# A change to a kernel

A Trainium2 kernel in raw Bass. Each change is traced through the code before it is run; then its result is given, and at the end why.

## The inputs

From the reference program:

~~~python
D_MODEL = 2048
BATCH = 1
SEQ = 256
DEPTH = 1
CHUNK = 64
LN_EPS = 1e-5
D_LRU = 1024
N_LRU_BLOCKS = 8
LRU_BLOCK = D_LRU // N_LRU_BLOCKS
CONV_W = 4
LRU_C = 8.0
N_HEADS = 8
HEAD_DIM = 128
D_ATT = N_HEADS * HEAD_DIM
N_IDX_HEADS = 16
IDX_DIM = 64
TOPK_MAX = 256
Q_BLOCK = 128
ROPE_THETA = 500000.0
ROT_ATT = HEAD_DIM // 4
ROT_IDX = IDX_DIM // 4
D_MIX = D_LRU + D_ATT
IN_SPLITS = (D_LRU, D_LRU, D_ATT, D_ATT, D_ATT, N_IDX_HEADS * IDX_DIM, IDX_DIM, N_IDX_HEADS)
D_IN = sum(IN_SPLITS)
PEER_HEADS = 8
N_KEYS = 128
N_EXPERTS = N_KEYS * N_KEYS
PEER_KEY_DIM = 256
PEER_TOPK = 16
TOK_BLOCK = 128
DEEPNORM_ALPHA = (2.0 * DEPTH) ** 0.25
DEEPNORM_BETA = (8.0 * DEPTH) ** -0.25
kernel_name = "hybrid_rglru_dsa_peer_deepnorm_adaln"
~~~

The reference program's inputs, by name, type and shape:

~~~text
x: float32 [1, 256, 2048]
c: float32 [1, 2048]
positions: int32 [1, 256]
w_ada: float32 [1, 2048, 12288]
b_ada: float32 [1, 12288]
w_in: float32 [1, 2048, 6224]
conv_w: float32 [1, 4, 1024]
conv_b: float32 [1, 1024]
w_rg_a: float32 [1, 8, 128, 128]
b_rg_a: float32 [1, 1024]
w_rg_x: float32 [1, 8, 128, 128]
b_rg_x: float32 [1, 1024]
lru_lambda: float32 [1, 1024]
k_idx_g: float32 [1, 64]
w_out: float32 [1, 2048, 2048]
ln1_g: float32 [1, 2048]
ln1_b: float32 [1, 2048]
w_pq: float32 [1, 2048, 2048]
peer_sub_keys: float32 [1, 8, 2, 128, 128]
peer_u: float32 [1, 16384, 2048]
peer_v: float32 [1, 16384, 2048]
ln2_g: float32 [1, 2048]
ln2_b: float32 [1, 2048]
~~~

## The kernel

This version passes the check below. Parts that the changes do not touch are left out, as marked.

~~~python
from contextlib import ExitStack
import numpy as np
import concourse.bass as bass
from concourse import mybir
ALU = mybir.AluOpType
ACT = mybir.ActivationFunctionType
AX = mybir.AxisListType
F32 = mybir.dt.float32
I32 = mybir.dt.int32
U32 = mybir.dt.uint32
P = 128
SEQ = 256
TB = SEQ // P
D = 2048
KT = D // P
D_LRU = 1024
NLT = D_LRU // P
CONV_W = 4
NH, HD = 8, 128
NI, ID = 16, 64
# ... lines 21 to 34 left out
PIECE_K = 4
NPIECE = KT // PIECE_K
CW = 512
RING = 3
ARING = 4
NGR = 8
NPAIR = 4
LO, HI = 0, 1
SH1, SC1, GT1, SH2, SC2, GT2 = range(6)
# ... lines 44 to 64 stand in the diff
JOBS += [("pq", 0, "act"), ("sc", 0, "act")]
for _c in range(1, 4):
    JOBS += [("pq", _c, "act"), ("sc", _c, "act")]
JOB_AT = {(kind, i): n for n, (kind, i, _) in enumerate(JOBS)}
JOB_ENG = [e for _, _, e in JOBS]
BC_SEEN = [i for k, i, _ in JOBS if k == "bc"]
PAR_C, PAR_BADA = 0, KT
PAR_CW, PAR_CB, PAR_BA, PAR_BX, PAR_LAM = 112, 144, 152, 160, 168
# ... lines 73 to 75 left out
class Steps:
    def __init__(self, eng, sem):
        self.eng, self.sem, self.n = eng, sem, 0
# ... lines 79 to 87 left out
    def seq(self, ins):
        self.mark(ins)
        self.settle()
# ... lines 91 to 95 left out
def build_layer(nc, x, c, positions, w_ada, b_ada, w_in, conv_w, conv_b, w_rg_a, b_rg_a, w_rg_x, b_rg_x,
                lru_lambda, k_idx_g, w_out, ln1_g, ln1_b, w_pq, peer_sub_keys, peer_u, peer_v, ln2_g, ln2_b, out):
    ctx = ExitStack()
    with ctx:
        def sb(name, shape, dt=F32):
            return ctx.enter_context(nc.sbuf_tensor(name, shape, dt))
        def sem(name):
            return ctx.enter_context(nc.semaphore(name))
        arena = sb("arena", [P, 64 * 256])
        ring = arena[:, 0:RING * PIECE_K * CW].rearrange("p (s k n) -> p s k n", s=RING, k=PIECE_K)
        A0 = RING * PIECE_K * CW
        A1 = A0 + ARING * PIECE_K * CW
        aring = arena[:, A0:A1].rearrange("p (s k n) -> p s k n", s=ARING, k=PIECE_K)
        partial = arena[:, A1:A1 + 4 * CW].rearrange("p (a c n) -> p a c n", a=2, c=2)
        gathered = arena[:, :].rearrange("p (s d) -> p s d", s=NGR)
        xres = sb("xres", [P, TB, D])
        uT = sb("uT", [P, KT, SEQ])
# ... lines 113 to 118 left out
        work = [lru[:, 32 + i * D:32 + (i + 1) * D] for i in range(5)]
# ... lines 120 to 126 left out
        BC_GT1, BC_G, BC_B, BC_SC2, BC_SH2 = range(5)
# ... lines 128 to 130 left out
        bc = work + [concatT[:, NLT:KT, :].rearrange("p n t -> p (n t)")]
        subkT = concatT[:, 0:NLT, :].rearrange("p n (a t) -> p (n a) t", a=2)
        sm = sb("sm", [P, 2, 1024])
# ... lines 134 to 139 left out
        stage = small[:, 512:768].rearrange("p (a n) -> p a n", a=2)
        ident = sb("ident", [P, P])
# ... lines 142 to 147 stand in the diff
        mod = sb("mod", [P, 6 * KT])
        pos_i = sb("pos_i", [P, TB], I32)
# ... lines 150 to 157 left out
        st2 = sb("st2", [P, TB, 4, 6])
        mv = sb("mv", [P, TB, 2])
        rstd = sb("rstd", [P, TB])
# ... lines 161 to 185 left out
        def scores_of(u):
            return sm[:, u, :] if u < 2 else work[1][:, 0:1024]
        piece_landed = [sem(f"piece_landed{i}") for i in range(RING)]
# ... lines 189 to 194 stand in the diff
        x_landed = [sem(f"x_landed{i}") for i in range(TB)]
        params_landed = sem("params_landed")
# ... lines 197 to 207 left out
        var_ready = sem("var_ready")
        std_ready = sem("std_ready")
        z_ready = sem("z_ready")
        zt_scaled = sem("zt_scaled")
        sT_ready = sem("sT_ready")
# ... lines 213 to 218 left out
        qk_roped = sem("qk_roped")
# ... lines 220 to 228 left out
        z2_ready = sem("z2_ready")
        u2_ready = sem("u2_ready")
# ... lines 231 to 243 left out
        out_ready = sem("out_ready")
        SRC = {"qi": (w_in, COL_QI), "q": (w_in, COL_Q), "k": (w_in, COL_Q + 1024), "v": (w_in, COL_Q + 2048),
# ... lines 246 to 251 stand in the diff
            eng.wait_ge(psum_full, JOB_AT[name] + 1)
        def await_taken(eng, name):
            n = JOB_AT[name]
            eng.wait_ge(psum_freed[JOB_ENG[n]], JOB_ENG[0:n + 1].count(JOB_ENG[n]))
        block = ctx.enter_context(nc.Block())
        @block.sync
        def _(sp_):
            for b in range(TB):
                sp_.dma_start(xres[:, b, :], x[0, b * P:(b + 1) * P, :]).then_inc(x_landed[b], 16)
            n = 0
# ... lines 262 to 275 stand in the diff
                sp_.dma_start(out[0, b * P:(b + 1) * P, :], xres[:, b, :]).then_inc(out_landed, 16)
            sp_.wait_ge(out_landed, 16 * TB)
        @block.gpsimd
        def _(pool):
# ... lines 280 to 287 stand in the diff
                    ada_landed[n % ARING], 16)
            for n in range(ARING):
# ... lines 290 to 292 left out
            g.memset(ones[:, :], 1.0).then_inc(consts_ready, 1)
# ... lines 294 to 298 left out
                g.memset(freq[:, RA + j:RA + j + 1], f).then_inc(consts_ready, 1)
            steps.settle()
# ... lines 301 to 309 stand in the diff
            for b in range(TB):
                with pool.Fori(0, PH // 2) as r:
                    for par in range(2):
# ... lines 313 to 323 left out
        def _(act):
            s = nc.scalar
            steps = Steps(act, act_step)
            def free(ins):
                ins.then_inc(psum_freed["act"], 1)
            def row(v, n):
                return v.rearrange("l (r p) -> (l r) p", p=P)[0:n]
            act.dma_start(paramA[PAR_C:PAR_C + KT, :], c.rearrange("l (r p) -> (l r) p", p=P)).then_inc(c_landed, 16)
            act.dma_start(paramA[PAR_BADA:PAR_BADA + 96, :], row(b_ada, 96)).then_inc(c_landed, 16)
            act.dma_start(paramB[0:32, :], conv_w[0].rearrange("j (n p) -> (j n) p", p=P)).then_inc(params_landed, 16)
            for i, v in enumerate((conv_b, b_rg_a, b_rg_x, lru_lambda)):
                act.dma_start(paramB[32 + 8 * i:40 + 8 * i, :], row(v, 8)).then_inc(params_landed, 16)
# ... lines 336 to 341 left out
            await_taken(act, ("par", 0))
            s.activation(sT[:, :], parT[:, PAR_C:PAR_C + KT], ACT.Silu).then_inc(sT_ready, 1)
# ... lines 344 to 354 stand in the diff
            act.wait_ge(lam_exp, 1)
            s.activation(sp[:, 1, :], sp[:, 0, :], ACT.Exp).then_inc(lam_exp, 1)
            await_job(act, ("kiwi", 0))
            free(s.copy(tok[:, :, T_KI:NT],
                        bank(("kiwi", 0)).rearrange("p (b n) -> p b n", b=TB)[:, :, 0:80]))
            def keep(kind, cc, at):
                await_job(act, (kind, cc))
                free(s.copy(tok[:, :, at + cc * CW:at + (cc + 1) * CW],
                            bank((kind, cc)).rearrange("p (b n) -> p b n", b=TB)))
            for b in range(TB):
                act.wait_ge(var_ready, TB + b + 1)
                s.activation(rstd[:, b:b + 1], rstd[:, b:b + 1], ACT.Sqrt).then_inc(std_ready, 1)
# ... lines 367 to 442 left out
            def broadcast_out(vec, slot):
                for i in range(2):
                    await_job(act, ("bc", (vec, i)))
                    free(s.copy(bc[slot][:, 1024 * i:1024 * (i + 1)], bank(("bc", (vec, i)))))
            act.dma_start(bc[BC_G], ln1_g[0].partition_broadcast(P)).then_inc(ln1_landed, 16)
            act.dma_start(bc[BC_B], ln1_b[0].partition_broadcast(P)).then_inc(ln1_landed, 16)
# ... lines 449 to 451 left out
            broadcast_out(SC2, BC_SC2)
            broadcast_out(SH2, BC_SH2)
            broadcast_out(GT2, BC_GT2)
# ... lines 455 to 465 stand in the diff
                    k = 8 * half + j
                    ins = s.activation(uT[:, k, b * P:(b + 1) * P], bank(("ut", i))[:, j * P:(j + 1) * P], ACT.Identity,
                                       bias=mod[:, SH2 * KT + k:SH2 * KT + k + 1],
                                       scale=mod[:, SC2 * KT + k:SC2 * KT + k + 1])
# ... lines 470 to 475 stand in the diff
                if i == 0:
                    act.wait_ge(z2_ready, TB)
                free(s.copy(qpT[:, 4 * i:4 * i + 4, :], bank(("pq", i)).rearrange("p (h t) -> p h t", h=4)))
                await_job(act, ("sc", i))
                free(s.copy(keyscore[:, :].rearrange("p (b n) -> p b n", b=TB)[:, :, 4 * P * i:4 * P * (i + 1)],
                            bank(("sc", i)).rearrange("p (b n) -> p b n", b=TB)))
                if i == 0:
                    await_taken(act, ("sc", 0))
                    s.copy(flat, keyscore[:, 0:256]).then_inc(stage_ready, 1)
            act.dma_start(bc[BC_G], ln2_g[0].partition_broadcast(P)).then_inc(ln2_landed, 16)
            act.dma_start(bc[BC_B], ln2_b[0].partition_broadcast(P)).then_inc(ln2_landed, 16)
            await_taken(act, ("sc", 3))
            for b in range(TB):
                with act.Fori(0, PH // 2) as r:
                    for par in range(2):
# ... lines 491 to 496 left out
                        s.activation(gel[:, par, :], dots[:, par, :], ACT.Gelu_apprx_tanh).then_inc(gel_ready, 1)
                        act.wait_ge(hk_ready, it + 1)
                        for k in range(PK):
                            act.wait_ge(v_started, it * PK + (k + PK - 8 + 2))
                            s.mul(diag[:, k // 4 % 2, k % 4, :], ident[:, :], hk[:, par, k:k + 1]).then_inc(diag_ready, 1)
            for b in range(TB):
                act.wait_ge(var_ready, 4 * TB + b + 1)
                s.activation(rstd[:, b:b + 1], rstd[:, b:b + 1], ACT.Sqrt).then_inc(std_ready, 1)
        @block.vector
        def _(dve):
            v = nc.vector
            steps = Steps(dve, dve_step)
# ... lines 509 to 515 stand in the diff
                    stats = st
                    for i in range(parts):
                        steps.mark(v.bn_stats(st[:, i, :], src[:, i * (w // parts):(i + 1) * (w // parts)]))
                    steps.settle()
                steps.seq(v.bn_aggr(mv[:, b, :], stats[:, 0:parts, :]))
                v.tensor_scalar(rstd[:, b:b + 1], mv[:, b, 1:2], EPS, None, ALU.add).then_inc(var_ready, 1)
# ... lines 522 to 534 stand in the diff
            C2 = 0.00193500518798828125
            C3 = float(TWO_PI - C1 - C2)
# ... lines 537 to 569 left out
            steps.seq(v.scalar_tensor_tensor(out=sp[:, 5, :], in0=sp[:, 5, :], scalar=2.0, in1=sp[:, 2, :],
                                             op0=ALU.mult, op1=ALU.add))
            steps.mark(v.tensor_scalar(nsp8[:, :], sp[:, 5, :], -8.0, None, ALU.mult))
# ... lines 573 to 616 stand in the diff
                cs = cos[:, :, f0:f0 + half].unsqueeze(2).to_broadcast([P, TB, heads, half])
                sn = sin[:, :, f0:f0 + half].unsqueeze(2).to_broadcast([P, TB, heads, half])
                n = TB * heads * half
# ... lines 620 to 628 left out
            await_taken(dve, ("kiwi", 0))
            for b in range(TB):
                ki = tok[:, b, T_KI:T_KI + ID]
                steps.seq(normalise(b, ki, ki))
                steps.seq(v.tensor_tensor(ki, ki, kig[:, :], ALU.mult))
            steps.seq(rope(T_KI, 1, ID, RI, RA))
# ... lines 635 to 642 stand in the diff
                await_taken(dve, ("xl", i))
                for j in range(CONV_W):
                    for n in range(4 * i, 4 * i + 4):
                        wj = parT[:, PAR_CW + j * NLT + n:PAR_CW + j * NLT + n + 1]
                        if j == 0:
                            ins = v.tensor_scalar(xc[:, n], xlp[:, n, 0:SEQ], wj, parT[:, PAR_CB + n:PAR_CB + n + 1],
                                                  ALU.mult, ALU.add)
                        else:
                            ins = v.scalar_tensor_tensor(out=xc[:, n], in0=xlp[:, n, j:j + SEQ], scalar=wj,
                                                         in1=xc[:, n], op0=ALU.mult, op1=ALU.add)
                        if j < CONV_W - 1:
                            steps.mark(ins)
                        else:
                            ins.then_inc(xc_ready, 1)
# ... lines 657 to 662 stand in the diff
                await_taken(dve, ("lg", i))
                for j in range(n):
# ... lines 665 to 668 left out
                    if h == 0:
                        ins = v.tensor_scalar(score[:, b, 0:keys], rl, wcol, None, ALU.mult)
                    else:
                        ins = v.scalar_tensor_tensor(out=score[:, b, 0:keys], in0=rl, scalar=wcol,
                                                     in1=score[:, b, 0:keys], op0=ALU.mult, op1=ALU.add)
                    if j == n - 1:
                        ins.then_inc(relu_used, 1)
# ... lines 676 to 684 left out
                    steps.seq(v.max(m8[:, :], score[:, b, 0:keys]))
                    steps.seq(v.match_replace(score[:, b, 0:keys], m8[:, :], score[:, b, 0:keys], TAKEN))
# ... lines 687 to 694 stand in the diff
            dve.wait_ge(decay_ready, NLT)
            steps.seq(v.tensor_tensor(ig[:, :, :], rg[:, :, :], rg[:, :, :], ALU.mult))
            v.scalar_tensor_tensor(out=th[:, :, :], in0=ig[:, :, :], scalar=1.0, in1=th[:, :, :], op0=ALU.add,
                                   op1=ALU.mult).then_inc(pow_ready, 1)
            dve.wait_ge(sqrt_ready, 1)
            steps.seq(v.tensor_tensor(xc[:, :, :], xc[:, :, :], th[:, :, :], ALU.mult))
            for n in range(NLT):
# ... lines 702 to 719 stand in the diff
                sc = scores_of(u).rearrange("p (h k) -> p h k", h=n)
                mx = amax[:, 8 * u:8 * u + n]
                free(v.scalar_tensor_tensor(out=sc, in0=bank(("at", u)).rearrange("p (h k) -> p h k", h=n),
# ... lines 723 to 725 left out
                await_taken(dve, ("at", u))
# ... lines 727 to 735 left out
            for u in range(len(UNITS)):
# ... lines 737 to 744 stand in the diff
                    if n:
                        await_job(dve, ("bc", BC_SEEN[n - 1]))
                    j = vec * KT + 8 * i
# ... lines 748 to 751 left out
            await_job(dve, ("pt", 1))
            diagonals(GT1)
            def residual(cc):
                await_job(dve, ("wo", cc))
# ... lines 756 to 759 left out
                await_taken(dve, ("wo", cc))
                steps.seq(v.scalar_tensor_tensor(out=xres[:, :, sl], in0=xres[:, :, sl], scalar=ALPHA, in1=tmp,
                                                 op0=ALU.mult, op1=ALU.add))
                for b in range(TB):
# ... lines 764 to 774 stand in the diff
            residual(3)
# ... lines 776 to 784 stand in the diff
            for b in range(TB):
                await_job(dve, ("ut", 2 * b + 1))
                dve.wait_ge(z2_ready, b + 1)
                steps.seq(v.tensor_tensor(u2[:, b, :], u2[:, b, :], bc[BC_SC2], ALU.mult))
                v.tensor_tensor(u2[:, b, :], u2[:, b, :], bc[BC_SH2], ALU.add).then_inc(u2_ready, 1)
            dve.wait_ge(u2_ready, TB)
# ... lines 791 to 829 left out
            for b in range(TB):
                steps.restart()
                with dve.Fori(0, PH // 2) as r:
                    for par in range(2):
                        it = r * 2 + (PH * b + par)
                        route(it, par)
                        for k in range(PK):
                            dve.wait_ge(row_landed[k % NGR], it * 64 + 16 * (k // NGR + 1))
                            v.scalar_tensor_tensor(out=gathered[:, k % NGR, :], in0=gathered[:, k % NGR, :], scalar=1.0,
                                                   in1=u2[:, b, :], op0=ALU.mult, op1=ALU.mult,
                                                   accum_out=dots[:, par, k:k + 1]).then_inc(slot_free[k % NGR], 1)
                        dve.wait_ge(gexp_ready, it + 1)
                        v.reciprocal(gsum[:, par:par + 1], gsum[:, par:par + 1]).then_inc(dots_done, 1)
                        dve.wait_ge(dots_done, it + 1)
                        dve.wait_ge(gel_ready, it + 1)
                        v.scalar_tensor_tensor(out=hk[:, par, :], in0=gexp[:, par, :], scalar=gsum[:, par:par + 1],
                                               in1=gel[:, par, :], op0=ALU.mult, op1=ALU.mult).then_inc(hk_ready, 1)
                    steps.restart()
            await_taken(dve, ("bc", (GT2, 1)))
            dve.wait_ge(ln2_landed, 32)
            for b in range(TB):
                dve.wait_ge(y_ready, b + 1)
                y = ps[:, 2 * b:2 * b + 2, :].rearrange("p a n -> p (a n)")
# ... lines 853 to 870 stand in the diff
                n = JOB_AT[name]
                if n >= NPAIR:
                    await_taken(pe, (JOBS[n - NPAIR][0], JOBS[n - NPAIR][1]))
                return bank(name)
            def stream(name, step):
# ... lines 876 to 884 stand in the diff
                def step(out_, k, w):
                    for b in range(TB):
                        last = t.matmul(out_[:, b * CW:(b + 1) * CW], act_T[:, k, b * P:(b + 1) * P], w,
                                        start=(k == 0), stop=(k == KT - 1))
                    return last
                return step
            def channel_step(out_, k, w):
                for j in range(4):
                    last = t.matmul(out_[:, j * SEQ:(j + 1) * SEQ], w[:, j * P:(j + 1) * P], uT[:, k, :],
                                    start=(k == 0 and j % 2 == 0), stop=(k == KT - 1), skip_group_check=True)
                return last
            def transposes(name, tiles, rows=P):
                out_ = start_job(name)
                for j, tile_ in enumerate(tiles):
                    n = tile_.shape[0]
                    last = t.transpose(out_[:, j * P:j * P + n], tile_, ident[0:n, 0:n])
                last.then_inc(psum_full, 1)
# ... lines 902 to 905 left out
            pe.wait_ge(c_landed, 32)
# ... lines 907 to 918 stand in the diff
            for b in range(TB):
                for k in range(KT):
                    last = t.matmul(out_[:, b * CW:b * CW + 80], uT[:, k, b * P:(b + 1) * P], w_tail[:, k, :],
                                    start=(k == 0), stop=(k == KT - 1))
# ... lines 923 to 935 stand in the diff
                out_ = start_job(("lg", i))
                for j in range(n):
# ... lines 938 to 940 left out
                    last = t.matmul(out_[:, o:o + keys], qiT[p0:p0 + ID, h // 2, b * P:(b + 1) * P],
# ... lines 942 to 947 stand in the diff
                out_ = start_job(("gate", i))
                pe.wait_ge(xc_ready, 2 * i + 2)
                for j in range(2):
                    for w in range(2):
                        o = (2 * j + w) * SEQ
                        last = t.matmul(out_[:, o:o + SEQ], gate_w[:, w, 2 * i + j, :], xc[:, 2 * i + j, :],
# ... lines 954 to 968 stand in the diff
                    token_transposes((kind, i), col, i)
            for u, (b, h0, n, keys) in enumerate(UNITS):
                out_ = start_job(("at", u))
                await_taken(pe, ("kt", 1))
                for j in range(n):
                    last = t.matmul(out_[:, j * keys:(j + 1) * keys], qT[:, h0 + j, b * P:(b + 1) * P],
# ... lines 975 to 981 stand in the diff
                pe.wait_ge(prob_ready, u + 1)
                transposes(("pt", u), [scores_of(u)[:, j * P:(j + 1) * P] for j in range(8)])
            def attend(u):
                b, h0, n, keys = UNITS[u]
                out_ = start_job(("pv", u))
                await_taken(pe, ("pt", u))
                await_taken(pe, ("v", 1))
                for j in range(n):
                    for i in range(keys // P):
                        last = t.matmul(out_[:, j * P:(j + 1) * P],
# ... lines 992 to 1001 left out
            def broadcast(vec):
                for i in range(2):
                    out_ = start_job(("bc", (vec, i)))
                    pe.wait_ge(diag_built, BC_SEEN.index((vec, i)) + 1)
                    for u in range(2):
                        last = t.matmul(out_[:, u * 512:(u + 1) * 512], ones[:, :],
                                        diag[:, u].rearrange("p k n -> p (k n)"), start=True, stop=True)
                    last.then_inc(psum_full, 1)
            broadcast(GT1)
# ... lines 1011 to 1020 stand in the diff
            broadcast(GT2)
# ... lines 1022 to 1024 left out
            for i in range(4):
                b, half = i // 2, i % 2
                pe.wait_ge(z2_ready, b + 1)
                transposes(("ut", i), [u2[:, b, (8 * half + k) * P:(8 * half + k + 1) * P] for k in range(8)])
            await_taken(pe, ("ut", 3))
            for c4 in range(4):
                stream(("pq", c4), channel_step)
                out_ = start_job(("sc", c4))
                await_taken(pe, ("pq", c4))
                for b in range(TB):
                    for j in range(4):
                        hp = 4 * c4 + j
                        last = t.matmul(out_[:, (4 * b + j) * P:(4 * b + j + 1) * P], qpT[:, hp, b * P:(b + 1) * P],
# ... lines 1038 to 1041 left out
            for b in range(TB):
                y = ps[:, 2 * b:2 * b + 2, :].rearrange("p a n -> p (a n)")
                for j in range(4):
                    last = t.matmul(y[:, j * 512:(j + 1) * 512], ones[:, :], zeros, start=True, stop=False,
# ... lines 1046 to 1079 left out
~~~

## The check

Each version is built for the chip and then run in the instruction-level simulator with its race detector on. The run must end, and the outputs must be finite and agree with the reference within bounds. A version can fail by a data race, a semaphore race, a deadlock, NaN or inf, wrong values, a read of memory that it has not written, or a refusal by the build. The simulator fills memory that was never written with NaN and refuses most reads of bytes that still belong to an earlier tile.

## Change 1, to the kernel above

~~~diff
--- before.py
+++ after.py
@@ -44,21 +44,32 @@
 CHUNKS = [(w, c) for w, n in (("qi", 2), ("xl", 2), ("gl", 2), ("q", 2), ("k", 2), ("v", 2), ("wo", 4), ("pq", 4))
           for c in range(n)]
 ADA = [(g, half) for g in (SH1, SC1, GT1, SC2, SH2, GT2) for half in range(2)]
+ADA_PE = 1
+PAIR_PIECES = 2 * NPIECE
+_dve = [(i, n) for i in range(len(ADA)) if i != ADA_PE for n in range(PAIR_PIECES)]
+ADA_PIECES = []
+for _n in range(PAIR_PIECES):
+    ADA_PIECES += _dve[3 * _n:3 * _n + 3] + [(ADA_PE, _n)]
+ADA_PIECES += _dve[3 * PAIR_PIECES:]
+ADA_POS = {piece: n for n, piece in enumerate(ADA_PIECES)}
+_pairs = [i for i in range(len(ADA)) if i != ADA_PE]
+ADA_SLOT = {i: n % 2 for n, i in enumerate(_pairs)}
+ADA_BEFORE = {i: _pairs[n - 2] for n, i in enumerate(_pairs) if n >= 2}
 JOBS = [("par", 0, "dve"), ("par", 1, "dve")]
-JOBS += [("zt", i, "act") for i in range(4)]
-JOBS += [("ada", i, "dve") for i in range(4)]
-JOBS += [("kiwi", 0, "act"), ("qi", 0, "act"), ("qi", 1, "act"), ("xl", 0, "act")]
-JOBS += [("kit", 0, "dve"), ("qit", 0, "act"), ("qit", 1, "act"), ("xl", 1, "act")]
+JOBS += [("row", 0, "act")] + [("zt", i, "act") for i in range(4)]
+JOBS += [("ada", 0, "dve"), ("row", 1, "act")] + [("ada", i, "dve") for i in range(1, 4)]
+JOBS += [("kiwi", 0, "act"), ("qi", 0, "act"), ("qi", 1, "act"), ("ada", 4, "dve"), ("xl", 0, "act")]
+JOBS += [("kit", 0, "dve"), ("qit", 0, "act"), ("qit", 1, "act"), ("ada", 5, "dve"), ("xl", 1, "act"), ("ada", 6, "dve")]
 JOBS += [("lg", i, "act") for i in range(6)]
-JOBS += [("gl", 0, "act"), ("gl", 1, "act")] + [("gate", i, "act") for i in range(4)]
-JOBS += [("q", 0, "act"), ("ada", 4, "dve"), ("ada", 5, "dve"), ("q", 1, "act"), ("k", 0, "act")]
-JOBS += [("ada", 6, "dve"), ("ada", 7, "dve"), ("k", 1, "act"), ("v", 0, "act"), ("ada", 8, "dve")]
+JOBS += [("gl", 0, "act"), ("ada", 7, "dve"), ("gl", 1, "act")] + [("gate", i, "act") for i in range(4)]
+JOBS += [("q", 0, "act"), ("ada", 8, "dve"), ("q", 1, "act"), ("ada", 9, "dve"), ("k", 0, "act"), ("ada", 10, "dve")]
+JOBS += [("k", 1, "act"), ("v", 0, "act"), ("ada", 11, "dve")]
 JOBS += [("qt", 0, "act"), ("qt", 1, "act"), ("kt", 0, "act"), ("kt", 1, "act")]
-JOBS += [("at", 0, "dve"), ("at", 1, "dve"), ("at", 2, "dve"), ("v", 1, "act"), ("ada", 9, "dve")]
+JOBS += [("at", 0, "dve"), ("at", 1, "dve"), ("at", 2, "dve"), ("v", 1, "act")]
 JOBS += [("pt", 0, "act"), ("pt", 1, "act"), ("pv", 0, "act"), ("pt", 2, "act"), ("pv", 1, "act"), ("pv", 2, "act")]
 JOBS += [("bc", (GT1, i), "act") for i in range(2)]
-JOBS += [("wo", 0, "dve"), ("ada", 10, "dve"), ("bc", (SC2, 0), "act"), ("bc", (SC2, 1), "act")]
-JOBS += [("wo", 1, "dve"), ("ada", 11, "dve"), ("bc", (SH2, 0), "act"), ("bc", (SH2, 1), "act")]
+JOBS += [("wo", 0, "dve"), ("bc", (SC2, 0), "act"), ("bc", (SC2, 1), "act")]
+JOBS += [("wo", 1, "dve"), ("bc", (SH2, 0), "act"), ("bc", (SH2, 1), "act")]
 JOBS += [("wo", 2, "dve"), ("wo", 3, "dve"), ("bc", (GT2, 0), "act"), ("bc", (GT2, 1), "act")]
 JOBS += [("skt", 0, "act"), ("skt", 1, "act")]
 JOBS += [("ut", i, "act") for i in range(4)]
@@ -142,6 +153,8 @@
         ones = sb("ones", [P, P])
         diag = sm[:, :, 512:1024].rearrange("p u (k n) -> p u k n", k=4)
         zeros = sm[:, 0, 0:512]
+        ada_row = sm[0:1, 0, :]
+        late = [w.rearrange("p (k n) -> p k n", k=PIECE_K) for w in work[2:5]]
         paramA, paramB = sm[:, 0, 0:P], sm[:, 1, 0:P]
         parT = sb("parT", [P, NPAR])
         sT = sb("sT", [P, KT])
@@ -189,6 +202,8 @@
         pieces_used = sem("pieces_used")
         ada_landed = [sem(f"ada_landed{i}") for i in range(ARING)]
         ada_summed = sem("ada_summed")
+        ada_multiplied = sem("ada_multiplied")
+        late_landed = [sem(f"late_landed{i}") for i in range(RING)]
         c_landed = sem("c_landed")
         psum_full = sem("psum_full")
         psum_freed = {"act": sem("psum_freed_by_act"), "dve": sem("psum_freed_by_dve")}
@@ -246,6 +261,26 @@
                "xl": (w_in, 0), "gl": (w_in, D_LRU), "wo": (w_out, 0), "pq": (w_pq, 0)}
         u_rows = peer_u[0]
         v_rows = peer_v[0]
+        LATE = (len(CHUNKS) - 4) * NPIECE + RING
+        def piece_place(n):
+            if n < LATE:
+                return ring[:, n % RING], piece_landed[n % RING], n // RING + 1
+            n -= LATE
+            return late[n % RING], late_landed[n % RING], n // RING + 1
+        def await_piece_used(eng, n):
+            if n % NPIECE == NPIECE - 1:
+                await_job(eng, CHUNKS[n // NPIECE])
+            else:
+                eng.wait_ge(pieces_used, n - n // NPIECE + 1)
+        def await_ada_used(eng, n):
+            on_pe = [i == ADA_PE for i, _ in ADA_PIECES[0:n + 1]]
+            used = on_pe.count(on_pe[n])
+            if on_pe[n] and used % NPIECE == 0:
+                await_job(eng, ("row", used // NPIECE - 1))
+            elif on_pe[n]:
+                eng.wait_ge(ada_multiplied, used - used // NPIECE)
+            else:
+                eng.wait_ge(ada_summed, used)
         def bank(name):
             return ps[:, JOB_AT[name] % NPAIR, :]
         def await_job(eng, name):
@@ -262,14 +297,15 @@
             for kind, col in CHUNKS:
                 w, c0 = SRC[kind]
                 for q in range(NPIECE):
-                    old = n - RING
-                    if old >= 0 and old % NPIECE == NPIECE - 1:
-                        await_job(sp_, CHUNKS[old // NPIECE])
-                    elif old >= 0:
-                        sp_.wait_ge(pieces_used, old - old // NPIECE + 1)
+                    if n == LATE:
+                        sp_.wait_ge(z2_ready, TB)
+                    elif LATE < n < LATE + RING:
+                        sp_.wait_ge(u2_ready, TB)
+                    elif n >= RING:
+                        await_piece_used(sp_, n - RING)
+                    place, landed, _ = piece_place(n)
                     src = w[0, q * PIECE_K * P:(q + 1) * PIECE_K * P, c0 + col * CW:c0 + (col + 1) * CW]
-                    sp_.dma_start(ring[:, n % RING], src.rearrange("(k p) n -> p k n", p=P)).then_inc(
-                        piece_landed[n % RING], 16)
+                    sp_.dma_start(place, src.rearrange("(k p) n -> p k n", p=P)).then_inc(landed, 16)
                     n += 1
             for b in range(TB):
                 sp_.wait_ge(out_ready, b + 1)
@@ -280,8 +316,9 @@
             g = nc.gpsimd
             def load_ada(n):
                 if n >= ARING:
-                    pool.wait_ge(ada_summed, n - ARING + 1)
-                (grp, half), cc, q = ADA[n // 8], n // 4 % 2, n % 4
+                    await_ada_used(pool, n - ARING)
+                i, m = ADA_PIECES[n]
+                (grp, half), cc, q = ADA[i], m // NPIECE, m % NPIECE
                 c0 = grp * D + (2 * half + cc) * CW
                 src = w_ada[0, q * PIECE_K * P:(q + 1) * PIECE_K * P, c0:c0 + CW]
                 g.dma_start(aring[:, n % ARING], src.rearrange("(k p) n -> p k n", p=P)).then_inc(
@@ -301,9 +338,9 @@
             g.affine_select(out=ident[:, :], in_=ident[:, :], compare_op=ALU.not_equal, fill=1.0, base=0,
                             pattern=[[-1, P]], channel_multiplier=1).then_inc(consts_ready, 1)
             g.iota(iota_i[:, :], pattern=[[1, PK]], base=0, channel_multiplier=0).then_inc(consts_ready, 1)
-            for n in range(ARING, 8 * len(ADA)):
+            for n in range(ARING, len(ADA_PIECES)):
                 load_ada(n)
-            await_job(pool, ("pq", 3))
+            await_piece_used(pool, LATE - 1)
             await_job(pool, ("ada", 11))
             for slot in slot_free:
                 pool.sem_inc(slot, 1)
@@ -344,11 +381,16 @@
             for b in range(TB):
                 act.wait_ge(var_ready, b + 1)
                 s.activation(rstd[:, b:b + 1], rstd[:, b:b + 1], ACT.Sqrt).then_inc(std_ready, 1)
+            def keep_row(i):
+                await_job(act, ("row", i))
+                free(s.copy(ada_row[:, i * CW:(i + 1) * CW], bank(("row", i))[0:1, 0:CW]))
+            keep_row(0)
             for i in range(4):
                 b, half = i // 2, i % 2
                 await_job(act, ("zt", i))
                 free(s.copy(uT[:, 8 * half:8 * half + 8, b * P:(b + 1) * P],
                             bank(("zt", i)).rearrange("p (k t) -> p k t", k=8)))
+            keep_row(1)
             act.wait_ge(ang_ready, 1)
             s.activation(sin[:, :, :], ang[:, :, :], ACT.Sin).then_inc(sincos_ready, 1)
             s.activation(cos[:, :, :], ang2[:, :, :], ACT.Sin).then_inc(sincos_ready, 1)
@@ -455,11 +497,10 @@
             for i in range(2):
                 await_job(act, ("skt", i))
                 free(s.copy(subkT[:, 8 * i:8 * i + 8, :], bank(("skt", i)).rearrange("p (n t) -> p n t", n=8)))
-            for b in range(TB):
-                for i in range(2):
-                    act.wait_ge(var_ready, 2 * TB + 2 * b + i + 1)
-                    s.activation(rstd[:, b:b + 1], rstd[:, b:b + 1], ACT.Sqrt).then_inc(std_ready, 1)
-            for i in range(4):
+            def deviation(b, i):
+                act.wait_ge(var_ready, 2 * TB + 2 * b + i + 1)
+                s.activation(rstd[:, b:b + 1], rstd[:, b:b + 1], ACT.Sqrt).then_inc(std_ready, 1)
+            def modulated(i):
                 b, half = i // 2, i % 2
                 await_job(act, ("ut", i))
                 for j in range(8):
@@ -470,6 +511,14 @@
                     if j < 7:
                         steps.mark(ins)
                 free(ins)
+            deviation(0, 0)
+            deviation(0, 1)
+            deviation(1, 0)
+            modulated(0)
+            modulated(1)
+            deviation(1, 1)
+            modulated(2)
+            modulated(3)
             flat = stage[:, :, :].rearrange("p a n -> p (a n)")
             for i in range(4):
                 await_job(act, ("pq", i))
@@ -509,7 +558,7 @@
             norms = [0]
             def free(ins):
                 ins.then_inc(psum_freed["dve"], 1)
-            def normalise(b, dst, src, stats=None):
+            def normalise(b, dst, src, stats=None, gain=None, offset=None):
                 w = src.shape[-1]
                 parts = max(1, w // 512)
                 if stats is None:
@@ -522,13 +571,61 @@
                 norms[0] += 1
                 dve.wait_ge(std_ready, norms[0])
                 steps.seq(v.reciprocal(rstd[:, b:b + 1], rstd[:, b:b + 1]))
+                if gain is not None:
+                    steps.seq(v.scalar_tensor_tensor(out=dst, in0=src, scalar=mv[:, b, 0:1], in1=gain,
+                                                     op0=ALU.subtract, op1=ALU.mult))
+                    return v.scalar_tensor_tensor(out=dst, in0=dst, scalar=rstd[:, b:b + 1], in1=offset,
+                                                  op0=ALU.mult, op1=ALU.add)
                 return v.tensor_scalar(dst, src, mv[:, b, 0:1], rstd[:, b:b + 1], ALU.subtract, ALU.mult)
-            for i, (c0, n) in enumerate(((0, 112), (112, 64))):
+            def channel_params(i, c0, n):
                 await_job(dve, ("par", i))
                 free(v.tensor_copy(parT[:, c0:c0 + n], bank(("par", i))[:, 0:n]))
+            def ada_sums(i):
+                dve.wait_ge(sT_ready, 1)
+                if i in ADA_BEFORE:
+                    await_job(dve, ("ada", ADA_BEFORE[i]))
+                for cc in range(2):
+                    acc = partial[:, ADA_SLOT[i], cc, :]
+                    for k in range(KT):
+                        n = ADA_POS[i, cc * NPIECE + k // PIECE_K]
+                        w = aring[:, n % ARING, k % PIECE_K, :]
+                        if k % PIECE_K == 0:
+                            dve.wait_ge(ada_landed[n % ARING], 16 * (n // ARING + 1))
+                        if k == 0:
+                            ins = v.tensor_scalar(acc, w, sT[:, k:k + 1], None, ALU.mult)
+                        else:
+                            ins = v.scalar_tensor_tensor(out=acc, in0=w, scalar=sT[:, k:k + 1], in1=acc,
+                                                         op0=ALU.mult, op1=ALU.add)
+                        if k % PIECE_K == PIECE_K - 1:
+                            ins.then_inc(ada_summed, 1)
+                            await_ada_used(dve, n)
+                        else:
+                            steps.seq(ins)
+            def ada_out(i):
+                group, half = ADA[i]
+                j = group * KT + 8 * half
+                await_job(dve, ("ada", i))
+                free(v.scalar_tensor_tensor(out=mod[:, j:j + 8], in0=bank(("ada", i))[:, 0:8],
+                                            scalar=0.0 if group in (SH1, SH2) else 1.0,
+                                            in1=parT[:, PAR_BADA + j:PAR_BADA + j + 8], op0=ALU.add, op1=ALU.add))
+                await_taken(dve, ("ada", i))
+            channel_params(0, 0, 112)
+            ada_sums(0)
+            channel_params(1, 112, 64)
             for b in range(TB):
                 dve.wait_ge(x_landed[b], 16)
                 normalise(b, z[:, b, :], xres[:, b, :]).then_inc(z_ready, 1)
+            ada_sums(2)
+            await_taken(dve, ("par", 0))
+            ada_out(0)
+            ada_sums(3)
+            ada_out(1)
+            ada_out(2)
+            ada_out(3)
+            await_taken(dve, ("zt", 3))
+            for k in range(KT):
+                v.tensor_scalar(uT[:, k, :], uT[:, k, :], mod[:, SC1 * KT + k:SC1 * KT + k + 1],
+                                mod[:, SH1 * KT + k:SH1 * KT + k + 1], ALU.mult, ALU.add).then_inc(zt_scaled, 1)
             await_taken(dve, ("par", 1))
             TWO_PI = 2.0 * np.pi
             C1 = 6.28125
@@ -573,44 +670,6 @@
             steps.mark(v.tensor_scalar(psp8[:, :], sp[:, 5, :], 8.0, None, ALU.mult))
             steps.mark(v.memset(xlp[:, :, 0:3], 0.0))
             steps.settle()
-            def ada_sums(i):
-                dve.wait_ge(sT_ready, 1)
-                if i >= 2:
-                    await_job(dve, ("ada", i - 2))
-                for cc in range(2):
-                    acc = partial[:, i % 2, cc, :]
-                    for k in range(KT):
-                        n = (2 * i + cc) * NPIECE + k // PIECE_K
-                        w = aring[:, n % ARING, k % PIECE_K, :]
-                        if k % PIECE_K == 0:
-                            dve.wait_ge(ada_landed[n % ARING], 16 * (n // ARING + 1))
-                        if k == 0:
-                            ins = v.tensor_scalar(acc, w, sT[:, k:k + 1], None, ALU.mult)
-                        else:
-                            ins = v.scalar_tensor_tensor(out=acc, in0=w, scalar=sT[:, k:k + 1], in1=acc,
-                                                         op0=ALU.mult, op1=ALU.add)
-                        if k % PIECE_K == PIECE_K - 1:
-                            ins.then_inc(ada_summed, 1)
-                            dve.wait_ge(ada_summed, n + 1)
-                        else:
-                            steps.seq(ins)
-            def ada_out(i):
-                group, half = ADA[i]
-                j = group * KT + 8 * half
-                await_job(dve, ("ada", i))
-                free(v.scalar_tensor_tensor(out=mod[:, j:j + 8], in0=bank(("ada", i))[:, 0:8],
-                                            scalar=0.0 if group in (SH1, SH2) else 1.0,
-                                            in1=parT[:, PAR_BADA + j:PAR_BADA + j + 8], op0=ALU.add, op1=ALU.add))
-                await_taken(dve, ("ada", i))
-            ada_sums(0)
-            for i in range(1, 4):
-                ada_sums(i)
-                ada_out(i - 1)
-            ada_out(3)
-            await_taken(dve, ("zt", 3))
-            for k in range(KT):
-                v.tensor_scalar(uT[:, k, :], uT[:, k, :], mod[:, SC1 * KT + k:SC1 * KT + k + 1],
-                                mod[:, SH1 * KT + k:SH1 * KT + k + 1], ALU.mult, ALU.add).then_inc(zt_scaled, 1)
             def rope(col, heads, width, half, f0):
                 xs = tok[:, :, col:col + heads * width].rearrange("p b (h w) -> p b h w", h=heads)
                 x1, x2 = xs[:, :, :, 0:half], xs[:, :, :, half:2 * half]
@@ -635,8 +694,12 @@
             for i in range(2):
                 v.tensor_copy(kd[:, :, ID * i:ID * (i + 1)], tok[:, :, T_KI:T_KI + ID]).then_inc(kd_ready, 1)
             steps.seq(v.tensor_scalar(tok[:, :, T_WI:T_WI + NI], tok[:, :, T_WI:T_WI + NI], NI ** -0.5, None, ALU.mult))
+            ada_sums(4)
+            ada_sums(5)
             await_taken(dve, ("qi", 1))
             rope(T_QI, NI, ID, RI, RA).then_inc(qi_roped, 1)
+            ada_out(4)
+            ada_sums(6)
             await_job(dve, ("kit", 0))
             free(v.tensor_copy(kdT, bank(("kit", 0))[:, 0:SEQ]))
             def conv(i):
@@ -657,6 +720,9 @@
                     if j < CONV_W - 1:
                         steps.settle()
             conv(0)
+            ada_out(5)
+            ada_sums(7)
+            ada_out(6)
             conv(1)
             seen = 0
             for i, (b, h0, n, keys) in enumerate(LG_UNITS):
@@ -687,8 +753,8 @@
             for b in range(TB):
                 keys = (b + 1) * P
                 steps.seq(v.tensor_scalar(score[:, b, 0:keys], score[:, b, 0:keys], TAKEN / 2, NEG, ALU.is_gt, ALU.mult))
-            ada_sums(4)
-            ada_sums(5)
+            ada_sums(8)
+            ada_out(7)
             dve.wait_ge(xc_ready, NLT)
             await_taken(dve, ("gate", 3))
             steps.seq(v.tensor_tensor(xc[:, :, :], xc[:, :, :], ig[:, :, :], ALU.mult))
@@ -702,18 +768,15 @@
                 steps.mark(v.tensor_tensor_scan(ig[:, n], rg[:, n], xc[:, n], 0.0, ALU.mult, ALU.add))
             steps.settle()
             v.tensor_tensor(concatT[:, 0:NLT, :], ig[:, :, :], concatT[:, 0:NLT, :], ALU.mult).then_inc(lru_done, 1)
-            ada_out(4)
-            ada_out(5)
-            ada_sums(6)
-            ada_sums(7)
-            ada_sums(8)
-            ada_out(6)
-            ada_out(7)
+            ada_out(8)
+            ada_sums(9)
+            ada_sums(10)
+            ada_out(9)
+            ada_sums(11)
+            ada_out(10)
             await_taken(dve, ("k", 1))
             rope(T_Q, 2 * NH, HD, RA, 0).then_inc(qk_roped, 1)
-            dve.wait_ge(qk_roped, 1)
-            ada_sums(9)
-            ada_out(8)
+            ada_out(11)
             def attention_scores(u):
                 b, h0, n, keys = UNITS[u]
                 await_job(dve, ("at", u))
@@ -737,8 +800,6 @@
                 attention_scores(u)
             for u in range(len(UNITS)):
                 probabilities(u)
-            ada_sums(10)
-            ada_out(9)
             def diagonals(vec):
                 for i in range(2):
                     n = BC_SEEN.index((vec, i))
@@ -764,11 +825,8 @@
                     steps.mark(v.bn_stats(st2[:, b, cc, :], xres[:, b, sl]))
             await_taken(dve, ("bc", (GT1, 1)))
             residual(0)
-            ada_sums(11)
-            ada_out(10)
             diagonals(SC2)
             residual(1)
-            ada_out(11)
             diagonals(SH2)
             residual(2)
             diagonals(GT2)
@@ -776,9 +834,7 @@
             steps.settle()
             dve.wait_ge(ln1_landed, 32)
             for b in range(TB):
-                steps.seq(normalise(b, xres[:, b, :], xres[:, b, :], st2[:, b]))
-                steps.seq(v.tensor_tensor(xres[:, b, :], xres[:, b, :], bc[BC_G], ALU.mult))
-                steps.seq(v.tensor_tensor(xres[:, b, :], xres[:, b, :], bc[BC_B], ALU.add))
+                steps.seq(normalise(b, xres[:, b, :], xres[:, b, :], st2[:, b], bc[BC_G], bc[BC_B]))
                 normalise(b, u2[:, b, :], xres[:, b, :]).then_inc(z2_ready, 1)
             v.memset(zeros, 0.0).then_inc(peer_zeros, 1)
             await_taken(dve, ("bc", (SH2, 1)))
@@ -853,18 +909,16 @@
                 steps.seq(v.tensor_tensor(u2[:, b, :], y, bc[BC_GT2], ALU.mult))
                 steps.seq(v.scalar_tensor_tensor(out=xres[:, b, :], in0=xres[:, b, :], scalar=ALPHA, in1=u2[:, b, :],
                                                  op0=ALU.mult, op1=ALU.add))
-                steps.seq(normalise(b, xres[:, b, :], xres[:, b, :]))
-                steps.seq(v.tensor_tensor(xres[:, b, :], xres[:, b, :], bc[BC_G], ALU.mult))
-                v.tensor_tensor(xres[:, b, :], xres[:, b, :], bc[BC_B], ALU.add).then_inc(out_ready, 1)
+                normalise(b, xres[:, b, :], xres[:, b, :], gain=bc[BC_G], offset=bc[BC_B]).then_inc(out_ready, 1)
         @block.tensor
         def _(pe):
             t = nc.tensor
             piece = [0]
             def ada_total(i):
                 out_ = start_job(("ada", i))
-                pe.wait_ge(ada_summed, 2 * NPIECE * (i + 1))
+                await_ada_used(pe, ADA_POS[i, PAIR_PIECES - 1])
                 for j in range(8):
-                    last = t.matmul(out_[:, j:j + 1], partial[:, i % 2, j // 4, j % 4 * P:(j % 4 + 1) * P],
+                    last = t.matmul(out_[:, j:j + 1], partial[:, ADA_SLOT[i], j // 4, j % 4 * P:(j % 4 + 1) * P],
                                     ones[:, 0:1], start=True, stop=True)
                 last.then_inc(psum_full, 1)
             def start_job(name):
@@ -876,9 +930,10 @@
                 out_ = start_job(name)
                 for q in range(NPIECE):
                     n = piece[0]
-                    pe.wait_ge(piece_landed[n % RING], 16 * (n // RING + 1))
+                    place, landed, count = piece_place(n)
+                    pe.wait_ge(landed, 16 * count)
                     for kk in range(PIECE_K):
-                        last = step(out_, q * PIECE_K + kk, ring[:, n % RING, kk, :])
+                        last = step(out_, q * PIECE_K + kk, place[:, kk, :])
                     last.then_inc(psum_full if q == NPIECE - 1 else pieces_used, 1)
                     piece[0] += 1
             def token_step(act_T):
@@ -907,12 +962,31 @@
             transposes(("par", 0), [paramA[0:112, :]])
             pe.wait_ge(params_landed, 16 * 5)
             transposes(("par", 1), [paramB[0:64, :]])
+            def ada_row_of(cc):
+                out_ = start_job(("row", cc))
+                for q in range(NPIECE):
+                    n = ADA_POS[ADA_PE, cc * NPIECE + q]
+                    pe.wait_ge(ada_landed[n % ARING], 16 * (n // ARING + 1))
+                    for kk in range(PIECE_K):
+                        k = q * PIECE_K + kk
+                        last = t.matmul(out_[0:1, 0:CW], sT[:, k:k + 1], aring[:, n % ARING, kk, :],
+                                        start=(k == 0), stop=(k == KT - 1))
+                    last.then_inc(ada_multiplied if q < NPIECE - 1 else psum_full, 1)
+            pe.wait_ge(sT_ready, 1)
+            ada_row_of(0)
             for i in range(4):
                 b, half = i // 2, i % 2
                 pe.wait_ge(z_ready, b + 1)
                 transposes(("zt", i), [z[:, b, (8 * half + k) * P:(8 * half + k + 1) * P] for k in range(8)])
-            for i in range(4):
-                ada_total(i)
+            ada_total(0)
+            ada_row_of(1)
+            out_ = start_job(("ada", ADA_PE))
+            await_taken(pe, ("row", 1))
+            for j in range(8):
+                last = t.matmul(out_[:, j:j + 1], ada_row[:, j * P:(j + 1) * P], ones[0:1, 0:1], start=True, stop=True)
+            last.then_inc(psum_full, 1)
+            ada_total(2)
+            ada_total(3)
             pe.wait_ge(zt_scaled, KT)
             pe.wait_ge(tail_landed, 16)
             out_ = start_job(("kiwi", 0))
@@ -923,13 +997,16 @@
             last.then_inc(psum_full, 1)
             stream(("qi", 0), token_step(uT))
             stream(("qi", 1), token_step(uT))
+            ada_total(4)
             stream(("xl", 0), channel_step)
             pe.wait_ge(kd_ready, 2)
             transposes(("kit", 0), [kd[:, b, :] for b in range(TB)])
             pe.wait_ge(qi_roped, 1)
             token_transposes(("qit", 0), T_QI, 0)
             token_transposes(("qit", 1), T_QI, 1)
+            ada_total(5)
             stream(("xl", 1), channel_step)
+            ada_total(6)
             await_taken(pe, ("kit", 0))
             await_taken(pe, ("qit", 1))
             for i, (b, h0, n, keys) in enumerate(LG_UNITS):
@@ -942,6 +1019,7 @@
                                     kdT[p0:p0 + ID, 0:keys], start=True, stop=True)
                 last.then_inc(psum_full, 1)
             stream(("gl", 0), channel_step)
+            ada_total(7)
             stream(("gl", 1), channel_step)
             pe.wait_ge(gates_landed, 32)
             for i in range(4):
@@ -954,15 +1032,14 @@
                                         start=True, stop=True)
                 last.then_inc(psum_full, 1)
             stream(("q", 0), token_step(uT))
-            ada_total(4)
-            ada_total(5)
+            ada_total(8)
             stream(("q", 1), token_step(uT))
+            ada_total(9)
             stream(("k", 0), token_step(uT))
-            ada_total(6)
-            ada_total(7)
+            ada_total(10)
             stream(("k", 1), token_step(uT))
             stream(("v", 0), token_step(uT))
-            ada_total(8)
+            ada_total(11)
             pe.wait_ge(qk_roped, 1)
             for kind, col in (("qt", T_Q), ("kt", T_K)):
                 for i in range(2):
@@ -975,7 +1052,6 @@
                                     kT[:, h0 + j, 0:keys], start=True, stop=True)
                 last.then_inc(psum_full, 1)
             stream(("v", 1), token_step(uT))
-            ada_total(9)
             def turn(u):
                 if u == 2:
                     await_job(pe, ("pv", 0))
@@ -1011,10 +1087,8 @@
             pe.wait_ge(lru_done, 1)
             await_taken(pe, ("pv", 2))
             stream(("wo", 0), token_step(concatT))
-            ada_total(10)
             broadcast(SC2)
             stream(("wo", 1), token_step(concatT))
-            ada_total(11)
             broadcast(SH2)
             stream(("wo", 2), token_step(concatT))
             stream(("wo", 3), token_step(concatT))
~~~

### Trace

1. Hunks, in order.
- Job table: `ADA_PE = 1`, `ADA_PIECES`, `ADA_SLOT`, `ADA_BEFORE`; `JOBS` gains ("row",0/1) and moves the ada jobs, so bank pairs change.
- Buffers: `ada_row = sm[0:1,0,:]`, `late` over `work[2:5]`. Semaphores: `ada_multiplied`, three `late_landed`.
- Helpers `piece_place`, `await_piece_used`, `await_ada_used`.
- Sync: late pieces with new waits. Pool: new load order, and `await_piece_used(pool, LATE - 1)` replaces the pq3 wait.
- ACT: `keep_row`; `deviation` and `modulated` interleaved.
- DVE: `normalise` with gain and offset; ada work moved; `wait_ge(qk_roped, 1)` removed.
- PE: `ada_row_of`, a K=1 turn of the row into `mod` layout, ada totals moved, streams through `piece_place`.

2. Ada piece order. `_dve` begins with i=0, 2, 3. Positions: 0-2 are (0,0..2), 3 is (1,0), 7 is (1,1), 15 is (1,3), 19 is (1,4), 31 is (1,7). Every PE piece lies at n%4=3. Position 32 onward is DVE only. DVE calls sums 0,2,3,4,...,11, the same order as its pieces. `ada_summed` ends at 88, and no DVE wait exceeds its count.

3. Is a slot reloaded too early? Load 7 waits on piece 3: used=1, `ada_multiplied` >= 1. Load 19 waits on piece 15: used=4, job row0. Load 23 waits on 19: used=5, 5-1=4, the first increment of row1. Load 35 waits on 31: used=8, job row1. DVE then waits `ada_landed[3]` >= 16*9=144, which is the ninth load. Every reload is gated by its reader's completion.

4. Can the start deadlock? Numbers: par 0-1, row0 2, zt 3-6, ada0 7, row1 8, ada1-3 9-11. Row0 needs position 15, and loads 14 and 15 need piece 10 summed, so DVE must pass `normalise`. ACT makes those two square roots before `keep_row(0)`, so it advances. `ada_total(0)` waits zt0 taken. `ada_sums(3)` waits only job ada0. Row1 needs position 31, behind loads 28-30, which need pieces of sums(3); those do not depend on row1. `ada_out(1)` comes after sums(3). No cycle.

5. `ada_row` shares bytes with `paramA`. Does the copy hit a live parameter? ACT writes after psum_full reaches row0; PE had waited `c_landed`, 32 and finished par0 before that. It covers 1024 columns of partition 0, and row0 plus row1 fill all of them before PE's `await_taken(pe, ("row", 1))`: six ACT frees (row0, four zt, row1). The matmul has lhsT [1,128], rhs `ones[0:1,0:1]`, out [128,1], which is the right transpose. The row product has K=128, M=1, N=512, one 2 KiB bank, with start at k=0 only.

6. Partial sums. Slots: 0→0, 2→1, 3→0, 4→1, then alternating to 11→0. `ADA_BEFORE[3]`=0, [4]=2, [11]=9. The `await_job` on that ada precedes the overwrite, and `ada_total` reads the same slot. `await_taken(dve, ("par", 0))` stands before the first `ada_out`, so the bias columns are visible.

7. Bank reuse mid-run. ada4 15, xl0 16, kit 17, qit 18-19, ada5 20, xl1 21, ada6 22, lg 23-28. qit1 waits ada4 taken; DVE does `ada_out(4)` right after rope. xl1 waits kit taken; DVE needs only sums(6) before it, gated by job 15. lg1 (24) waits ada5 taken, after conv(0). lg3 (26) waits ada6 taken, before conv(1). gate2 (34) waits ada7 (30), and `ada_out(7)` precedes the DVE wait on gate3. All orders are open.

8. Later: q0 36, ada8 37, q1 38, ada9 39, k0 40, ada10 41, k1 42, v0 43, ada11 44. `ada_total(9)` needs sums(9), which follows the recurrence and its waits on `decay_ready` and `sqrt_ready`. ACT's place for those is in lines left out; if it came after keeping k0 there would be a cycle, but nothing printed shows that. Then v0 waits ada9 taken (`ada_out(9)` after sums(10)), qt0 waits ada10, and `ada_out(11)` is reachable because PE issues ada11 before waiting `qk_roped`.

9. Removed `qk_roped` wait on DVE. What follows is `ada_out(11)`, touching `mod`, `parT` and PSUM; the next DVE work waits for ("at",0), and PE waited `qk_roped` before it. That chain replaces the wait.

10. Late pieces. LATE=16*4+3=67; pieces 67..79. Piece 67 goes to `work[2]`=BC_B after `z2_ready` 2; the last BC_B read is settled before `normalise(1, u2)` signals. Pieces 68 and 69 go to work[3] and work[4] (SC2, SH2) after `u2_ready` 2, which the last SH2 reader raises. Piece 70 waits piece 67: 67%4=3, job pq0. Piece 71 waits `pieces_used` >= 68-17+1=52, exact. The PE side takes `16 * count` from the same function. ACT's ln2 DMA into BC_B follows sc3, hence all pieces. Whether `qpT` or `keyscore` overlaps work[2:5] is in left-out lines; no printed line shows it.

11. Pool: gathers overwrite the ring and aring. Piece 66 waits `pieces_used` >= 66-16+1=51, the number of non-final pieces in 0..66. PE uses pieces in order, so the ring is idle; job ada11 covers partial and aring. Later pieces do not touch the arena.

12. ACT order. Square roots: var counts 5, 6, 7, then modulated(0) and (1), then 8. ut0 and ut1 need `z2_ready` 1, raised after the second root. The fourth root serves `normalise(1, u2)`, which waits; PE needs it only from ut2 on. No circle. DVE's `std_ready` count follows the same sequence.

13. Fused norm: ((x-mean)*gain), settled, then *rstd+offset equals the old value. Operands all start at partition 0, so the quadrant hazard the Trainium skill's VectorE page describes does not arise. The same-engine read-after-write it warns of is closed by `steps.seq` on the first instruction. The last instruction carries the signal.

14. Weighing: the riskiest new access is the late DMA into `work[2]`, closed by `sp_.wait_ge(z2_ready, TB)`; the ordering around ada9 rests on unprinted ACT lines. No printed line produces a fault, so a pass is the expected result.

Verdict before the run: it passes the check (chance of passing: 79 in 100).

### Result

The version passed the check.

## Why change 1 passed

A near version deadlocked:

~~~text
DeadlockException: Deadlock detected!
simulate(): machine quiescent with 52 timeline(s) still parked — deadlock:
  core 0 I-1131: parked on SemWait { wait: SyncWait { sync_type: semaphore, id: 114, ant_name: Some("psum_full"), wait_mode: sem_ge_imm, wait_value: Some(3), wait_reg: None }, receive_overhead_ns: 8 }
  core 0 I-1822: parked on SemWait { wait: SyncWait { sync_type: semaphore, id: 114, ant_name: Some("psum_full"), wait_mode: sem_ge_imm, wait_value: Some(8), wait_reg: None }, receive_overhead_ns: 11 }
[cut]
~~~

From that version to this one (the hunks that bear on the fault; 2 others are left out):

~~~diff
--- before.py
+++ after.py
@@ -53,7 +53,10 @@
 ADA_PIECES += _dve[3 * PAIR_PIECES:]
 ADA_POS = {piece: n for n, piece in enumerate(ADA_PIECES)}
+_pairs = [i for i in range(len(ADA)) if i != ADA_PE]
+ADA_SLOT = {i: n % 2 for n, i in enumerate(_pairs)}
+ADA_BEFORE = {i: _pairs[n - 2] for n, i in enumerate(_pairs) if n >= 2}
 JOBS = [("par", 0, "dve"), ("par", 1, "dve")]
 JOBS += [("row", 0, "act")] + [("zt", i, "act") for i in range(4)]
-JOBS += [("ada", i, "dve") for i in range(4)]
+JOBS += [("ada", 0, "dve"), ("row", 1, "act")] + [("ada", i, "dve") for i in range(1, 4)]
 JOBS += [("kiwi", 0, "act"), ("qi", 0, "act"), ("qi", 1, "act"), ("ada", 4, "dve"), ("xl", 0, "act")]
 JOBS += [("kit", 0, "dve"), ("qit", 0, "act"), ("qit", 1, "act"), ("ada", 5, "dve"), ("xl", 1, "act"), ("ada", 6, "dve")]
@@ -272,10 +275,11 @@
         def await_ada_used(eng, n):
             on_pe = [i == ADA_PE for i, _ in ADA_PIECES[0:n + 1]]
-            if on_pe[n] and on_pe.count(True) == PAIR_PIECES:
-                await_job(eng, ("row", 0))
+            used = on_pe.count(on_pe[n])
+            if on_pe[n] and used % NPIECE == 0:
+                await_job(eng, ("row", used // NPIECE - 1))
             elif on_pe[n]:
-                eng.wait_ge(ada_multiplied, on_pe.count(True))
+                eng.wait_ge(ada_multiplied, used - used // NPIECE)
             else:
-                eng.wait_ge(ada_summed, on_pe.count(False))
+                eng.wait_ge(ada_summed, used)
         def bank(name):
             return ps[:, JOB_AT[name] % NPAIR, :]
@@ -378,6 +382,8 @@
                 act.wait_ge(var_ready, b + 1)
                 s.activation(rstd[:, b:b + 1], rstd[:, b:b + 1], ACT.Sqrt).then_inc(std_ready, 1)
-            await_job(act, ("row", 0))
-            free(s.copy(ada_row, bank(("row", 0))[0:1, :]))
+            def keep_row(i):
+                await_job(act, ("row", i))
+                free(s.copy(ada_row[:, i * CW:(i + 1) * CW], bank(("row", i))[0:1, 0:CW]))
+            keep_row(0)
             for i in range(4):
                 b, half = i // 2, i % 2
@@ -385,4 +391,5 @@
                 free(s.copy(uT[:, 8 * half:8 * half + 8, b * P:(b + 1) * P],
                             bank(("zt", i)).rearrange("p (k t) -> p k t", k=8)))
+            keep_row(1)
             act.wait_ge(ang_ready, 1)
             s.activation(sin[:, :, :], ang[:, :, :], ACT.Sin).then_inc(sincos_ready, 1)
@@ -576,8 +583,8 @@
             def ada_sums(i):
                 dve.wait_ge(sT_ready, 1)
-                if i >= 2:
-                    await_job(dve, ("ada", i - 2))
+                if i in ADA_BEFORE:
+                    await_job(dve, ("ada", ADA_BEFORE[i]))
                 for cc in range(2):
-                    acc = partial[:, i % 2, cc, :]
+                    acc = partial[:, ADA_SLOT[i], cc, :]
                     for k in range(KT):
                         n = ADA_POS[i, cc * NPIECE + k // PIECE_K]
@@ -612,6 +619,6 @@
             await_taken(dve, ("par", 0))
             ada_out(0)
+            ada_sums(3)
             ada_out(1)
-            ada_sums(3)
             ada_out(2)
             ada_out(3)
@@ -956,28 +963,29 @@
             pe.wait_ge(params_landed, 16 * 5)
             transposes(("par", 1), [paramB[0:64, :]])
-            out_ = start_job(("row", 0))
+            def ada_row_of(cc):
+                out_ = start_job(("row", cc))
+                for q in range(NPIECE):
+                    n = ADA_POS[ADA_PE, cc * NPIECE + q]
+                    pe.wait_ge(ada_landed[n % ARING], 16 * (n // ARING + 1))
+                    for kk in range(PIECE_K):
+                        k = q * PIECE_K + kk
+                        last = t.matmul(out_[0:1, 0:CW], sT[:, k:k + 1], aring[:, n % ARING, kk, :],
+                                        start=(k == 0), stop=(k == KT - 1))
+                    last.then_inc(ada_multiplied if q < NPIECE - 1 else psum_full, 1)
             pe.wait_ge(sT_ready, 1)
-            for m in range(PAIR_PIECES):
-                n = ADA_POS[ADA_PE, m]
-                pe.wait_ge(ada_landed[n % ARING], 16 * (n // ARING + 1))
-                for kk in range(PIECE_K):
-                    k = m % NPIECE * PIECE_K + kk
-                    last = t.matmul(out_[0:1, m // NPIECE * CW:(m // NPIECE + 1) * CW], sT[:, k:k + 1],
-                                    aring[:, n % ARING, kk, :], start=(k == 0), stop=(k == KT - 1))
-                last.then_inc(ada_multiplied if m < PAIR_PIECES - 1 else psum_full, 1)
+            ada_row_of(0)
             for i in range(4):
                 b, half = i // 2, i % 2
                 pe.wait_ge(z_ready, b + 1)
                 transposes(("zt", i), [z[:, b, (8 * half + k) * P:(8 * half + k + 1) * P] for k in range(8)])
-            for i in range(4):
-                if i != ADA_PE:
-                    ada_total(i)
-                else:
-                    out_ = start_job(("ada", i))
-                    await_taken(pe, ("row", 0))
-                    for j in range(8):
-                        last = t.matmul(out_[:, j:j + 1], ada_row[:, j * P:(j + 1) * P], ones[0:1, 0:1],
-                                        start=True, stop=True)
-                    last.then_inc(psum_full, 1)
+            ada_total(0)
+            ada_row_of(1)
+            out_ = start_job(("ada", ADA_PE))
+            await_taken(pe, ("row", 1))
+            for j in range(8):
+                last = t.matmul(out_[:, j:j + 1], ada_row[:, j * P:(j + 1) * P], ones[0:1, 0:1], start=True, stop=True)
+            last.then_inc(psum_full, 1)
+            ada_total(2)
+            ada_total(3)
             pe.wait_ge(zt_scaled, KT)
             pe.wait_ge(tail_landed, 16)
~~~

The easiest place to break is the start, where Pool loads the pieces in one order for two readers. `ADA_PIECES` puts the fourth PE piece, (1,3), at position 15, behind load 14. Load 14 waits until piece 10, the first of pair 2, has been summed.

In the near version `ada_sums(2)` ran `await_job(dve, ("ada", i - 2))` before it summed any piece. That is job 7, so `psum_full` >= 8, the second printed wait. PE could not raise it: ("row", 0), job 2, came first and wanted all eight PE pieces. ACT's `await_job(act, ("row", 0))` is the printed wait for 3. The engine tie is likely, since the message names no engine, but both values fit.

Here `if i in ADA_BEFORE` exempts pair 2, so piece 10 is summed and row 0 ends. Row 1 needs position 31. Loads 28 to 30 ahead of it wait for pieces 24 to 26, which belong to pair 3. `ada_sums(3)` waits only for job ada 0, which PE now issues through `ada_total(0)` before `ada_row_of(1)`. It also stands before `ada_out(1)`, whose job follows row 1.

The deciding rule comes from the code: an in-order engine may not wait for a job when that job, or one ahead of it on the engine that issues it, needs the waiting engine's own later work. The simulator pass covers this schedule; a chip was not run.

The trace in hindsight. The forecast was right. Step 4 decided it: it placed `ada_sums(2)`, `ada_total(0)`, row 1 and `ada_sums(3)` correctly and saw that `ada_out(1)` must follow, though it did not spell out that pair 2 has no predecessor to wait for; step 6 gave that table. Steps 3 and 7 recount correctly. One clause of step 4 is too strong: it says that the pieces of sums(3) do not depend on row1. Load 23 waits until row 1 has used piece 19, and load 27 until it has used piece 23, so pieces 24 to 30 need row 1 to have begun. They do not need row 1 to have ended, and its first piece, 19, can be loaded before it begins, so the conclusion of no cycle holds. Step 8 left the place of ACT's `decay_ready` and `sqrt_ready` signals open, and step 10 left a possible overlap of `work[2:5]` with `qpT` or `keyscore` open; both rested on left-out lines, and the pass settles them for the simulator only.

To carry over. When two engines share one in-order stream of loaded pieces, find for each engine's job the last position it needs, and check that every earlier piece can be consumed without waiting for that same job or a later one on its engine.
